# A change to a kernel

A Trainium2 kernel in raw Bass. Each change is traced through the code before it is run; then its result is given, and at the end why.

## The inputs

From the reference program:

~~~python
D_MODEL = 2048
BATCH = 1
SEQ = 256
DEPTH = 2
N_A = DEPTH // 2
N_B = DEPTH - N_A
EXPAND = 2
D_INNER = EXPAND * D_MODEL
SSM_HEAD_DIM = 64
N_SSM_HEADS = D_INNER // SSM_HEAD_DIM
D_STATE = 128
N_GROUPS = 8
HEADS_PER_GROUP = N_SSM_HEADS // N_GROUPS
CONV_W = 4
CONV_DIM = D_INNER + 2 * N_GROUPS * D_STATE
IN_DIM = D_INNER + CONV_DIM + N_SSM_HEADS
CHUNK = 128
DIFF_HEAD_DIM = 64
N_DIFF_HEADS = D_MODEL // (2 * DIFF_HEAD_DIM)
Q_BLOCK = 128
NUM_BUCKETS = 32
MAX_DISTANCE = 128
D_FF = 4 * D_MODEL
NORM_EPS = 1e-6
kernel_name = "yoco_mamba2_diffattn_block"
~~~

The reference program's inputs, by name, type and shape:

~~~text
x: float32 [1, 256, 2048]
a_in_proj: float32 [1, 2048, 10304]
a_conv_w: float32 [1, 4, 6144]
a_conv_b: float32 [1, 6144]
a_dt_bias: float32 [1, 64]
a_A_log: float32 [1, 64]
a_D: float32 [1, 64]
a_gate_norm_w: float32 [1, 4096]
a_out_proj: float32 [1, 4096, 2048]
kv_norm_w: float32 [2048]
w_k: float32 [2048, 2048]
w_v: float32 [2048, 2048]
rel_bias: float32 [32, 16]
b_w_q: float32 [1, 2048, 2048]
b_lambda_q1: float32 [1, 64]
b_lambda_k1: float32 [1, 64]
b_lambda_q2: float32 [1, 64]
b_lambda_k2: float32 [1, 64]
b_subln_w: float32 [1, 128]
b_out_proj: float32 [1, 2048, 2048]
norm_pre_mix: float32 [2, 2048]
norm_post_mix: float32 [2, 2048]
norm_pre_mlp: float32 [2, 2048]
norm_post_mlp: float32 [2, 2048]
mlp_w1: float32 [2, 2048, 8192]
mlp_w2: float32 [2, 8192, 2048]
~~~

## The kernel

This version passes the check below. Parts that the changes do not touch are left out, as marked.

~~~python
from contextlib import ExitStack
import numpy as np
import concourse.bass as bass
from concourse import mybir
F32 = mybir.dt.float32
F32R = mybir.dt.float32r
I32 = mybir.dt.int32
BF16 = mybir.dt.bfloat16
ALU = mybir.AluOpType
ACT = mybir.ActivationFunctionType
AX = mybir.AxisListType.X
P = 128
D = 2048
S = 256
MT = S // P
DI = 2 * D
G = 8
R = 8
# ... lines 19 to 27 left out
HG = 4
# ... lines 29 to 31 left out
BLK = 512
KT = D // P
NT = D // BLK
PIECES = 4
# ... lines 36 to 91 left out
    def __init__(self, slabs, blocks, before, per_block=1):
# ... lines 93 to 115 left out
class Tally:
    def __init__(self, engine, sem):
        self.engine, self.sem, self.base, self.k, self.at = engine, sem, 0, 0, 0
    def mark(self, ins):
        ins.then_inc(self.sem, 1)
        self.k += 1
    def wait(self, back=0):
        self.engine.wait_ge(self.sem, self.at + self.k - back)
# ... lines 124 to 130 left out
def column_bcast(ap, n):
    return ap.unsqueeze(2).to_broadcast([ap.shape[0], ap.shape[1], n])
def piece(n):
    return slice(n * D // PIECES, (n + 1) * D // PIECES)
def build(nc, w, out):
# ... lines 136 to 175 left out
    with ctx:
        def sb(name, shape, dt=F32, stack=ctx):
            return stack.enter_context(nc.sbuf_tensor(name, shape, dt))
        rooms = {}
        def halves(name, shape, phase, stack=ctx):
            n = shape[1] * shape[2]
            room = stack.enter_context(nc.sbuf_tensor(name, [P, 2 * n + phase // 4], F32R, align_bytes=UNIT))
            rooms[name] = room
            return [room[:, phase // 4 + i * n:phase // 4 + (i + 1) * n].rearrange("p (k n) -> p k n", k=shape[1])
# ... lines 185 to 209 left out
        junk = sb("junk", [P, 2 * MT, BLK], BF16)
# ... lines 211 to 216 left out
        part = sb("part", [P, MT, NT + 2 + PIECES])
        ssy, ssh = part[:, :, 0:NT + 1], part[:, :, NT + 2:]
# ... lines 219 to 227 left out
        def mb(name, shape, dt=F32):
            return sb(name, shape, dt, mem)
# ... lines 230 to 282 left out
        cum_dram = nc.dram_tensor("cum_scratch", [NH, S], F32, kind="Internal").ap()
        bias_dram = nc.dram_tensor("bias_scratch", [HEADS, P + S], F32, kind="Internal").ap()
# ... lines 285 to 287 left out
        x_in = [sem(f"x_in{n}") for n in range(PIECES)]
# ... lines 289 to 295 left out
        y_sq, yw_ready, h_new, h_sq, rms_ready = sem("y_sq"), sem("yw_ready"), sem("h_new"), sem("h_sq"), sem("rms_ready")
# ... lines 297 to 325 left out
        def _(sp):
            def load(s, src, tiles):
                free = sp.lower_val(s.n + 1 - RING if isinstance(s.n, int) else sp.snap(s.n + 1 - RING))
                dst = raw[:, s.raw, :].rearrange("p (t n) -> p t n", t=tiles)
                dma = sp.dma_start(dst, src.rearrange("(t p) n -> p t n", p=P))
# ... lines 331 to 346 left out
            def rows(dst, lo, vec):
                n = vec.shape[0] // P
                sp.dma_start(dst[lo:lo + n, :], vec.rearrange("(r c) -> r c", c=P)).then_inc(small_in, 16)
            for n in range(PIECES):
                src = w["x"][0, :, piece(n)]
                sp.dma_start(h[:, :, piece(n)], src.rearrange("(t p) n -> p t n", p=P)).then_inc(x_in[n], 16)
# ... lines 353 to 407 left out
        def _(pool):
# ... lines 409 to 412 left out
            chain.mark(g_.memset(ident[:, :], 0.0))
            chain.mark(g_.memset(causal[:, :], 1.0))
            chain.wait()
# ... lines 416 to 419 left out
            pool.wait_ge(x_in[PIECES - 1], 16)
# ... lines 421 to 432 left out
            chain.mark(last)
            chain.wait()
# ... lines 435 to 443 left out
            def sum_squares(g):
                pool.wait_ge(g_sq, g)
                chain.mark(g_.tensor_tensor(out=zs[:, 0:2, :], in0=zs[:, 0:2, :], in1=zs[:, 2:4, :], op=ALU.add))
                chain.wait()
                g_.tensor_tensor(out=zs[:, 0, :], in0=zs[:, 0, :], in1=zs[:, 1, :], op=ALU.add).then_inc(g_added, 1)
            def group(g):
                if above(g):
                    pool.wait_ge(silu_done, 2 * g)
                for lo, n, at0 in ((0, 4, g * 4), (4, 1, 32 + g), (5, 1, 40 + g)):
                    for tp in range(TAPS + 1):
                        col = P * (1 + tp // 2) + 48 * (tp % 2)
                        last = g_.tensor_copy(cpar[:, tp, lo:lo + n], par[:, bass.ds(col + at0, n)])
                last.then_inc(cpar_ready, 1)
                if above(g):
                    pool.wait_ge(ecb_ready, g)
                else:
                    pool.wait_ge(expd_ready, 1)
                g_.tensor_copy(gcum[:, :, :], cum[:, :, bass.ds(g * R, R)]).then_inc(gcum_ready, 1)
                if not above(g):
                    pool.wait_ge(cumt_ready, 1)
                    pool.dma_start(cum_dram, cumt[0:NH, :]).then_inc(cum_out, 16)
                    pool.wait_ge(cum_out, 16)
                src = cum_dram[bass.ds(g * R, R), :].rearrange("r s -> (r s)").partition_broadcast(P)
                pool.dma_start(cumb[:, :, :].rearrange("p r s -> p (r s)"), src).then_inc(cumb_in, 16)
                if above(g):
                    sum_squares(g)
                pool.wait_ge(xs_ready, g + 1)
                if above(g):
                    pool.wait_ge(h_ready, g)
                chain.mark(g_.tensor_copy(gpar[:, :], par[:, bass.ds(80 + g * 4, 4)]))
                for c in range(MT):
                    last = g_.tensor_tensor(
                        out=xd[:, c, :].rearrange("p (r d) -> p r d", r=R), in0=xs[:, c, :].rearrange("p (r d) -> p r d", r=R),
                        in1=column_bcast(dt[:, c, bass.ds(g * R, R)], PD), op=ALU.mult)
                    chain.mark(last)
                    if c == 0:
                        chain.wait()
                        g_.tensor_tensor(out=xe[:, :].rearrange("p (r d) -> p r d", r=R),
                                         in0=xd[:, 0, :].rearrange("p (r d) -> p r d", r=R),
                                         in1=column_bcast(todend[:, bass.ds(g * R, R)], PD),
                                         op=ALU.mult).then_inc(xe_ready, 1)
                g_.tensor_tensor(out=yg[:, :, :], in0=conv[:, 0:4, :], in1=column_bcast(dcol[:, bass.ds(g * 4, 4)], S),
                                 op=ALU.mult).then_inc(pool_ready, 1)
            pool.wait_ge(par_ready, 2)
            group(0)
            pool.dma_start(postw[:, :], w["norm_post_mix"][0].partition_broadcast(P)).then_inc(postw_in, 16)
            zero_y(0)
            with pool.Fori(0, G - 1) as t:
                chain.enter(t, 4)
                group(t + 1)
            chain.leave(G - 1, 4)
            sum_squares(G)
            next_postw(1, w["norm_post_mlp"][0])
            zero_y(1)
            next_postw(2, w["norm_post_mix"][1])
            def tab_load(g):
                src = bass.AP(tensor=bias_dram.tensor, offset=g * (HG * (P + S)) + 1,
                              ap=[[1, P], [P + S, HG], [1, S]])
                pool.dma_start(tab[:, :, :], src).then_inc(tab_in, 16)
            pool.wait_ge(bias_out, 16)
            pool.wait_ge(h_new, 2 * H_STEPS)
            tab_load(0)
            zero_y(2)
            with pool.Fori(0, QG - 1) as t:
                pool.wait_ge(lg_ready, HG * (t + 1))
                tab_load(t + 1)
            next_postw(3, w["norm_post_mlp"][1])
            zero_y(3)
            pool.wait_ge(postw_in, 16 * 4)
            for nt in range(2):
                cols = slice(nt * BLK, (nt + 1) * BLK)
                pool.wait_ge(y_sq, Y_SUMS * 3 + nt + 1)
                g_.tensor_tensor(out=y[:, 0, cols], in0=y[:, 0, cols], in1=postw[:, cols], op=ALU.mult).then_inc(end_first, 1)
        @block.scalar
        def _(act):
            chain = Tally(act, act_chain)
            sc = nc.scalar
            def split(s, lo=0):
                act.wait_ge(raw_in[s.raw], s.arrived)
                if isinstance(s.n, int) and s.n >= FIRST_HELD:
                    act.wait_ge(slab_used, s.n - 2 * LEAD + 1)
                elif above(s.n, LEAD - 1):
                    act.wait_ge(slab_used, s.n - LEAD + 1)
                sc.activation(slot_of(s, lo)[0], raw_of(s), ACT.Copy).then_inc(hi_ready, 1)
            def square_sum(slot, src, dst, done):
                sc.activation(junk[:, slot, 0:src.shape[-1]], src, ACT.Square, accum_out=dst).then_inc(done, 1)
            def h_squares(r, p):
                act.wait_ge(h_new, H_STEPS * (r - 1) + MT * (p + 3))
                if p >= 2:
                    act.wait_ge(h_sq, MT * PIECES * r + MT * (p - 1))
                for t in range(MT):
                    square_sum(MT * (p % 2) + t, h[:, t, piece(p)], ssh[:, t, p:p + 1], h_sq)
            def x_tile(r, i, j, dst, col):
                k = 2 * i + j
                return sc.activation(dst[:, k, :], ps[:, TURN_BANKS[r][i][j], j * S:(j + 1) * S], ACT.Copy,
                                     scale=par[:, col + k:col + k + 1])
            def x_half(r, i, dst, col, done):
                act.wait_ge(xt_done, KT // 2 * r + i + 1)
                x_tile(r, i, 0, dst, col)
                x_tile(r, i, 1, dst, col).then_inc(done, 1)
            def x_halves(r, tiles, col):
                for i in tiles:
                    x_half(r, i, xhi, col, x_hi)
            def xk_half(i):
                act.wait_ge(x_lo, KT + i + 1)
                x_tile(2, i, 0, khi, 64)
                x_tile(2, i, 1, khi, 64).then_inc(xk_hi, 1)
            def x_first(r, col):
                act.wait_ge(xt_first, r)
                x_tile(r, 0, 0, xhi, col).then_inc(x_first_hi, 1)
                act.wait_ge(xt_done, KT // 2 * r + 1)
                x_tile(r, 0, 1, xhi, col).then_inc(x_hi, 1)
            def spread_rs(r):
                act.wait_ge(rs_spread, r)
                sc.activation(rs_row[:, :], ps[:, SPREAD_BANK[r], 0:S], ACT.Copy).then_inc(rs_row_ready, 1)
            def output_norm(ph, r, i):
                added = NT * (ph.block0 + ph.blocks - 1)
                if i == 1:
                    root_table()
                for nt in {2: (0,), 4: (1,), 6: (2,)}.get(i, ()):
                    act.wait_ge(acc_added, added + nt + 1)
                    for t in range(MT):
                        square_sum(MT * (nt % 2) + t, y[:, t, nt * BLK:(nt + 1) * BLK], ssy[:, t, nt:nt + 1], y_sq)
                if i < 7:
                    return
                for n, (t, lo, hi) in enumerate(LAST_PARTS):
                    if n < 2:
                        act.wait_ge(part_added, 2 * r + n + 1)
                    else:
                        act.wait_ge(acc_added, added + NT)
                    sc.activation(junk[:, MT + t, lo:hi], y[:, t, (NT - 1) * BLK + lo:(NT - 1) * BLK + hi], ACT.Square,
                                  accum_out=ssy[:, t, NT - 1 + n // 2:NT + n // 2]).then_inc(y_sq, 1)
                take_root(sum_y, r + 2)
            def block_hi(dst):
                for f in range(4):
                    last = sc.activation(dst[:, f, :], yg[:, f, :], ACT.Copy, scale=gpar[:, f:f + 1])
                last.then_inc(b_hi, 1)
            def root_table():
                sc.activation(spare[:, :], part[:, 0, NT + 1:NT + 2], ACT.Sqrt)
            def take_root(total, count):
                act.wait_ge(summed, count)
                sc.activation(root, total, ACT.Sqrt, scale=1.0 / D).then_inc(rooted, 1)
            act.wait_ge(rows_cleared, 2)
            act.dma_start(par_rows[0:32, 0, :], w["norm_pre_mix"].rearrange("l (r c) -> (l r) c", c=P)).then_inc(norm_in, 16)
            root_table()
            for p in range(PIECES):
# ... lines 590 to 596 stand in the diff
            take_root(sum_h, 1)
            act.wait_ge(par_ready, 1)
            def scale_x(n):
                lo, hi = X_PIECES[n]
                act.wait_ge(x_scaled[1], MT)
                for t in range(MT):
                    sc.activation(y[:, t, lo:hi], h[:, t, lo:hi], ACT.Copy, scale=rsh[:, t:t + 1]).then_inc(x_scaled[n], 1)
            split(mix.slab(0))
            x_halves(0, (0, 1), 0)
            split(mix.slab(1))
            scale_x(2)
            split(mix.slab(2))
            x_halves(0, (2, 3), 0)
            split(mix.slab(3))
            scale_x(3)
            scale_x(4)
            def first_step(unit, i):
                if unit == "xs" and i < 2:
                    x_halves(0, ((4,), (5, 6, 7))[i], 0)
                if (unit, i) == ("xs", 5):
                    act.wait_ge(par_t, 2)
                    sc.activation(par[:, 32:], ps[:, 2, 32:], ACT.Copy).then_inc(par_ready, 1)
                    act.wait_ge(dt_v, 1)
                    sc.activation(tmp[:, 1, :, :], tmp[:, 0, :, :], ACT.Exp, scale=-1.0)
                    sc.activation(hd[:, 1, :], hd[:, 1, :], ACT.Exp).then_inc(dt_e, 1)
                    act.wait_ge(dt_l, 1)
                    sc.activation(tmp[:, 3, :, :], tmp[:, 2, :, :], ACT.Ln).then_inc(dt_e, 1)
                if (unit, i) == ("xs", 6):
                    act.wait_ge(par_ready, 2)
                    sc.mul(subw[:, :], par[:, 112:113], 1.0 - LAMBDA_INIT).then_inc(subw_ready, 1)
                if (unit, i) == ("bc", 1):
                    act.wait_ge(cum_ready, 1)
                    sc.activation(todend[:, :], todend[:, :], ACT.Exp).then_inc(expd_ready, 1)
                    act.wait_ge(lam_ready, 1)
                    sc.activation(neglam[:, 2:4], neglam[:, 0:2], ACT.Exp).then_inc(lam_e, 1)
            def mix_step(first, g, unit, i):
                z_first = first or is_last(g, G)
                group = g + 1 if unit == "acc" else g
                last_group = is_last(g, G)
                if first:
                    first_step(unit, i)
                if ((unit, i) == ("xs", 1) and not first) or ((unit, i) == ("acc", 1) and last_group):
                    act.wait_ge(gated, group)
                    sc.activation(zs[:, :, :], yg[:, :, :], ACT.Square).then_inc(g_sq, 1)
                if ((unit, i) == ("xs", 2) and not first) or ((unit, i) == ("acc", 2) and last_group):
                    block_hi(last_b[0] if unit == "acc" else bhi[0])
                if (unit, i) == ("xs", 7):
                    if not first:
                        act.wait_ge(silu_done, 2 * g)
                    for b in range(2):
                        sc.activation(pre[:, 2 * b:2 * b + 2, TAPS - 1:], ps[:, b, :].rearrange("p (f s) -> p f s", f=2),
                                      ACT.Copy).then_inc(pre_ready, 1)
                if (unit, i) == ("bc", 3):
                    sc.activation(pre[:, 4:6, TAPS - 1:], ps[:, 2, :].rearrange("p (f s) -> p f s", f=2),
                                  ACT.Copy).then_inc(pre_ready, 1)
                    act.wait_ge(conv_done, 2 * g + 1)
                    for f in range(4):
                        last = sc.activation(conv[:, f, :], conv[:, f, :], ACT.Silu, bias=cpar[:, TAPS, f:f + 1])
                    last.then_inc(silu_done, 1)
                if (unit, i) == SILU_BC[z_first]:
                    act.wait_ge(conv_done, 2 * g + 2)
                    for f in range(4, 6):
                        last = sc.activation(conv[:, f, :], conv[:, f, :], ACT.Silu, bias=cpar[:, TAPS, f:f + 1])
                    last.then_inc(silu_done, 1)
                if (unit, i) == DECAY[z_first]:
                    act.wait_ge(seg_done, g + 1)
                    for c in range(MT):
                        sc.activation(m[:, c, :, :], m[:, c, :, :], ACT.Exp).then_inc(decay_done, 1)
                    for half in range(2):
                        rows = slice(half * PD, (half + 1) * PD)
                        last = sc.activation(ecb[rows, :, :], cumb[rows, half::2, P:], ACT.Exp)
                    last.then_inc(ecb_ready, 1)
                if (unit, i) == SPREAD[z_first]:
                    act.wait_ge(spread_done, 2 * g + 1)
                    for c in range(MT):
                        last = sc.activation(xs[:, c, :], ps[:, c, :], ACT.Copy)
                    last.then_inc(xs_ready, 1)
                if (unit, i) == ("z", 7):
                    sc.activation(zs[:, :, :].rearrange("p (b f) s -> p b (f s)", b=2), ps[:, 3:5, :], ACT.Silu).then_inc(zs_ready, 1)
            def steps(ph, first_k, order, body, t=0, per=0, urgent=False, early=None):
                for k, (unit, i) in enumerate(order):
# ... lines 678 to 696 left out
            def mlp(ph, r, col):
                x_first(r, col)
                h_squares(r, 0)
                def low_sums(unit, i, s, b):
                    if i == 7 and unit in UP_BLOCK:
                        act.wait_ge(slab_used, s.used)
                        act.wait_ge(h_ready, ph.features(b + UP_BLOCK[unit] - 1))
                        sc.activation(relu[:, :, :].rearrange("p n (f s) -> p (n f) s", f=2), ps[:, 0:4, S:],
                                      ACT.Copy).then_inc(u_low, 1)
                def up(which, b):
                    act.wait_ge(u_ready, 2 * (8 * (r - 1) + b + 1))
                    for n in range(2):
                        last = sc.activation(bhi[which][:, 2 * n:2 * n + 2, :].rearrange("p f s -> p (f s)"),
                                             relu[:, n, :], ACT.Square)
# ... lines 711 to 733 left out
                for n, (t, nt, lo, hi) in enumerate(END_PARTS):
# ... lines 735 to 738 left out
                    square_sum(n % (2 * MT), y[:, t, nt * BLK + lo:nt * BLK + hi], ssy[:, t, col:col + 1], y_sq)
                    if n == 0:
                        root_table()
                    if n in (NT - 1, len(END_PARTS) - 1):
                        act.wait_ge(summed, r + 2 + t)
                        sc.activation(root[:, t:t + 1], sum_y[:, t:t + 1], ACT.Sqrt, scale=1.0 / D).then_inc(rooted, 1)
            mlp(mlp0, 1, 32)
            def attend(j, p, plan=USUAL_PLAN):
                for i in range(HG):
                    n = HG * p + i
                    if j == plan.logits[i] + 1:
                        act.wait_ge(lg_ready, n + 1)
                        for c in range(2):
                            sc.activation(lg[i % 2][:, c, 0:S], lg[i % 2][:, c, 0:S], ACT.Exp,
                                          bias=nmax[i % 2][:, c:c + 1], accum_out=psum_[i % 2][:, c:c + 1])
                            last = sc.activation(lg[i % 2][:, c, S:], lg[i % 2][:, c, S:], ACT.Exp,
                                                 bias=nmax[i % 2][:, 2 + c:3 + c], accum_out=psum_[i % 2][:, 2 + c:3 + c])
                        last.then_inc(ex_ready, 1)
                    if j == plan.turn_weights[i]:
                        act.wait_ge(at_t, n + 1)
                        sc.activation(att_t[:, :], ps[:, plan.weights_bank, 0:S + P], ACT.Copy).then_inc(at_copied, 1)
                    if j == plan.out[i]:
                        act.wait_ge(o_done, n + 1)
                        for c in range(MT):
                            square_sum(c, ps[:, plan.out_bank, c * P:(c + 1) * P], ssa[:, i, c:c + 1], o_sq)
                    if j == plan.turn_out[i]:
                        act.wait_ge(ot_done, n + 1)
                        sc.activation(att_b[p][0][:, i, :], ps[:, plan.turned_banks[i], 0:S], ACT.Copy, scale=subw[:, :]).then_inc(b_hi, 1)
            def att_step(first, g, unit, i):
# ... lines 768 to 775 left out
                if (unit, i) == ("k", 7 if first else 0):
                    sc.activation(qt[:, :, :].rearrange("p f s -> p (f s)"), ps[:, 0:2, :].rearrange("p b n -> p (b n)"),
# ... lines 778 to 782 left out
                if i == 7 and unit == "v":
                    for t in range(MT):
                        last = sc.activation(v[:, t, :], ps[:, 5 + t, :], ACT.Copy, scale=rsh[:, t:t + 1])
# ... lines 786 to 795 left out
            for n, (bank, lo, hi) in enumerate(END_TURNED):
                act.wait_ge(end_done, n + 1)
                sc.activation(h[:, 1, lo:hi], ps[:, bank, 0:hi - lo], ACT.Copy).then_inc(end_copied, 1)
# ... lines 799 to 801 left out
        def _(dve):
# ... lines 803 to 809 left out
            def link(ins):
                chain.mark(ins)
                chain.wait()
            def inverse_rms(dst, src, n, eps, halves=range(MT)):
                def each(ins):
                    for t in halves:
                        chain.wait(back=len(halves) - 1)
                        chain.mark(ins(slice(t, t + 1)))
                def times_square(out, scale):
                    each(lambda c: ve.scalar_tensor_tensor(out=out[:, c], in0=dst[:, c], scalar=scale[:, c], in1=dst[:, c],
                                                           op0=ALU.mult, op1=ALU.mult))
                def plus_times(out, a, plus, b):
                    each(lambda c: ve.scalar_tensor_tensor(out=out[:, c], in0=a[:, c], scalar=plus, in1=b[:, c],
                                                           op0=ALU.add, op1=ALU.mult))
                ts = slice(halves[0], halves[-1] + 1)
                for out, by in ((rs_x, 1.0), (rs_h, -SEED_SLOPE), (rs_k, CUBIC)):
                    chain.mark(ve.tensor_scalar(out[:, ts], src[:, ts], by / n, by * eps, ALU.mult, ALU.add))
                chain.wait(back=2)
                chain.mark(ve.tensor_scalar(dst[:, ts].bitcast(I32), rs_x[:, ts].bitcast(I32), -0.5, float(SEED_BITS),
                                            ALU.mult, ALU.add))
                chain.wait()
                times_square(rs_a, rs_h)
                plus_times(dst, rs_a, SEED_SLOPE * SEED_PLUS, dst)
                times_square(rs_a, rs_k)
                plus_times(rs_a, rs_a, -1.25 / CUBIC, rs_a)
                plus_times(dst, rs_a, 1.875, dst)
                chain.wait()
            def inverse_by_root(dst, total, sums, count, halves=range(MT)):
# ... lines 838 to 840 left out
                chain.mark(ve.tensor_scalar(rs_h[:, ts], total[:, ts], -0.5 / D, None, ALU.mult))
                dve.wait_ge(rooted, count)
                link(ve.reciprocal(rs_x[:, ts], root[:, ts]))
                for t in halves:
                    c = slice(t, t + 1)
                    chain.mark(ve.scalar_tensor_tensor(out=rs_a[:, c], in0=rs_x[:, c], scalar=rs_h[:, c], in1=rs_x[:, c],
                                                       op0=ALU.mult, op1=ALU.mult))
                chain.wait()
                link(ve.scalar_tensor_tensor(out=dst[:, ts], in0=rs_a[:, ts], scalar=1.5, in1=rs_x[:, ts], op0=ALU.add, op1=ALU.mult))
            def diagonal(rs, done):
                for t in range(MT):
                    ve.tensor_scalar(diag[:, t, :], ident[:, :], rs[:, t:t + 1], None, ALU.mult).then_inc(done, 1)
# ... lines 853 to 875 left out
            def add_output(ph, b, i, banks=OUT_BANKS):
# ... lines 877 to 881 left out
                if ph is mix:
                    for t in range(MT):
                        last = ve.scalar_tensor_tensor(out=cols[:, t, :], in0=ps[:, bank + t, :], scalar=rsg[:, t:t + 1],
                                                       in1=cols[:, t, :], op0=ALU.mult, op1=ALU.add)
                    last.then_inc(acc_added, 1)
                    return
                ve.tensor_tensor(out=cols, in0=cols, in1=ps[:, bank:bank + 2, :], op=ALU.add).then_inc(acc_added, 1)
            def inverse_rms_of_h(r):
                dve.wait_ge(h_sq, MT * PIECES * (r + 1))
                link(ve.reduce_sum(sum_h, ssh, AX))
# ... lines 892 to 907 left out
            def weigh_y(r, nt, halves=range(MT)):
# ... lines 909 to 912 left out
                ins = ve.tensor_tensor(out=y[:, ts, cols], in0=y[:, ts, cols],
# ... lines 914 to 916 left out
            def last_output(ph, r, i):
# ... lines 918 to 920 left out
                for n, (t, lo, hi) in enumerate(LAST_PARTS):
# ... lines 922 to 926 left out
                    if ph is mix:
                        ins = ve.scalar_tensor_tensor(out=cols, in0=total, scalar=rsg[:, t:t + 1], in1=cols,
                                                      op0=ALU.mult, op1=ALU.add)
                    else:
                        ins = ve.tensor_tensor(out=cols, in0=cols, in1=total, op=ALU.add)
# ... lines 932 to 935 left out
            def residual(r, n):
                lo, hi = H_PIECES[n]
                dve.wait_ge(yw_ready, NT * r + lo // BLK + 1)
                for t in range(MT):
                    ve.scalar_tensor_tensor(out=h[:, t, lo:hi], in0=y[:, t, lo:hi], scalar=rsy[:, t:t + 1],
                                            in1=h[:, t, lo:hi], op0=ALU.mult, op1=ALU.add).then_inc(h_new, 1)
# ... lines 942 to 946 left out
                y_factor(r, 2)
                residual(r, 0)
                residual(r, 1)
                dve.wait_ge(x_first_hi, r + 1)
                x_tile(r + 1, 0, 0, xhi, xlo, col).then_inc(x_first_lo, 1)
                dve.wait_ge(x_hi, KT // 2 * (r + 1) + 1)
                x_tile(r + 1, 0, 1, xhi, xlo, col).then_inc(x_lo, 1)
                residual(r, 2)
                if ph is att:
                    xk_halves((0,))
                    split(ph.slab(2))
                    residual(r, 3)
                    x_halves(r + 1, (1,), col)
                    split(ph.slab(3))
                    xk_halves((1,))
                    return
                split(ph.slab(2))
                residual(r, 3)
                x_halves(r + 1, (1,), col)
                weigh_y(r, 2, (1,))
                split(ph.slab(3))
            def end_add(n):
                t, nt, lo, hi = END_PARTS[n]
                cols = y[:, t, nt * BLK + lo:nt * BLK + hi]
                dve.wait_ge(end_part, n + 1)
                ve.tensor_tensor(out=cols, in0=cols, in1=ps[:, END_PART_BANKS[n], lo:hi], op=ALU.add).then_inc(end_added, 1)
            def end_weigh(n):
                t, nt, lo, hi = END_PARTS[n]
                cols = slice(nt * BLK + lo, nt * BLK + hi)
                dve.wait_ge(y_sq, Y_SUMS * 3 + n + 1)
                ve.tensor_tensor(out=y[:, t, cols], in0=y[:, t, cols], in1=postw[:, cols], op=ALU.mult).then_inc(end_weighed, 1)
            def end_factor(t):
                dve.wait_ge(y_sq, Y_SUMS * 3 + (Y_SUMS if t else NT))
                inverse_by_root(rsy, sum_y, ssy_and_eps, 5 + t, (t,))
            def end_residual(n, weighed, count):
                t, nt, lo, hi = END_PARTS[n]
                cols = slice(nt * BLK + lo, nt * BLK + hi)
                dve.wait_ge(weighed, count)
                ve.scalar_tensor_tensor(out=h[:, t, cols], in0=y[:, t, cols], scalar=rsy[:, t:t + 1], in1=h[:, t, cols],
                                        op0=ALU.mult, op1=ALU.add).then_inc(end_h, 1)
            def last_norm():
                dve.wait_ge(postw_in, 16 * 4)
                dve.wait_ge(acc_added, NT * (mlp1.block0 + mlp1.blocks - 1))
                end_add(0)
                end_add(1)
                end_add(2)
                end_weigh(2)
                end_add(3)
                end_factor(0)
                end_weigh(3)
                end_residual(0, end_first, 1)
                end_add(4)
                end_residual(1, end_first, 2)
                end_weigh(4)
                end_residual(2, end_weighed, 1)
                end_add(5)
                end_residual(3, end_weighed, 2)
                end_add(6)
                end_weigh(5)
                end_add(7)
                end_weigh(6)
                end_add(8)
                end_weigh(7)
                end_factor(1)
                ve.tensor_scalar(diag[:, 1, :], ident[:, :], rsy[:, 1:2], None, ALU.mult).then_inc(end_diag, 1)
                end_residual(4, end_weighed, 3)
                end_weigh(8)
                end_residual(5, end_weighed, 4)
                end_residual(8, end_weighed, 7)
            def block_lo(hi, lo):
                for f in range(4):
                    last = ve.scalar_tensor_tensor(out=lo[:, f, :], in0=yg[:, f, :], scalar=gpar[:, f:f + 1],
                                                   in1=hi[:, f, :].bitcast(F32), op0=ALU.mult, op1=ALU.subtract)
                last.then_inc(h_ready, 1)
            def gate_factor(g):
                dve.wait_ge(g_summed, g)
                ve.tensor_copy(ssg, ps[:, 7, 0:MT]).then_inc(sums_read, 1)
                dve.wait_ge(sums_read, g)
                inverse_rms(rsg, ssg, BLK, 1e-5)
            chain.mark(ve.memset(ssy[:, 0, NT:], 0.0))
# ... lines 1027 to 1032 stand in the diff
                lo, hi = X_PIECES[n]
                for t in range(MT):
                    ve.tensor_scalar(y[:, t, lo:hi], h[:, t, lo:hi], rsh[:, t:t + 1], None, ALU.mult).then_inc(x_scaled[n], 1)
            dve.wait_ge(par_ready, 1)
            split(mix.slab(0))
            x_halves(0, (0, 1), 0)
            split(mix.slab(1))
            split(mix.slab(2))
            x_halves(0, (2, 3), 0)
            split(mix.slab(3))
            def lambdas():
                dve.wait_ge(lam_in, 64)
                for i in range(2):
                    link(ve.tensor_tensor(out=lamv[:, 2 * i, :], in0=lamv[:, 2 * i, :], in1=lamv[:, 2 * i + 1, :], op=ALU.mult))
                    last = ve.reduce_sum(neglam[:, i:i + 1], lamv[:, 2 * i, :], AX)
                last.then_inc(lam_ready, 1)
            def time_steps():
                dve.wait_ge(heads_in, 48)
                dve.wait_ge(dt_done, 1)
                parts = ps[:, 7, 0:4 * NH].rearrange("p (c q n) -> p c q n", c=MT, q=2)
                link(ve.tensor_tensor(out=dt[:, :, :], in0=parts[:, :, 1, :],
                                      in1=hd[:, 0, :].unsqueeze(1).to_broadcast([P, MT, NH]), op=ALU.add))
                link(ve.tensor_tensor(out=dt[:, :, :], in0=dt[:, :, :], in1=parts[:, :, 0, :], op=ALU.add))
                link(ve.tensor_scalar(tmp[:, 0, :, :], dt[:, :, :], -1.0, None, ALU.mult))
                ve.tensor_tensor(out=tmp[:, 0, :, :], in0=tmp[:, 0, :, :], in1=dt[:, :, :], op=ALU.max).then_inc(dt_v, 1)
                link(ve.tensor_scalar(dt[:, :, :], dt[:, :, :], 0.0, None, ALU.max))
                for half in range(2):
                    rows = slice(half * PD, (half + 1) * PD)
                    ve.tensor_copy(dcol[rows, :], hd[rows, 2, half::2])
                dve.wait_ge(dt_e, 1)
                ve.tensor_scalar(tmp[:, 2, :, :], tmp[:, 1, :, :], 1.0, None, ALU.add).then_inc(dt_l, 1)
                dve.wait_ge(dt_l, 1)
                link(ve.tensor_scalar(tmp[:, 0, :, :], tmp[:, 2, :, :], 1.0, None, ALU.is_equal))
                link(ve.scalar_tensor_tensor(out=da[:, :, :], in0=tmp[:, 2, :, :], scalar=-1.0,
                                             in1=tmp[:, 0, :, :], op0=ALU.add, op1=ALU.add))
                link(ve.reciprocal(da[:, :, :], da[:, :, :]))
                link(ve.tensor_tensor(out=da[:, :, :], in0=da[:, :, :], in1=tmp[:, 1, :, :], op=ALU.mult))
                dve.wait_ge(dt_e, 2)
                link(ve.tensor_tensor(out=tmp[:, 3, :, :], in0=tmp[:, 3, :, :], in1=tmp[:, 0, :, :], op=ALU.add))
                link(ve.tensor_tensor(out=tmp[:, 3, :, :], in0=tmp[:, 3, :, :], in1=da[:, :, :], op=ALU.mult))
                link(ve.tensor_tensor(out=dt[:, :, :], in0=dt[:, :, :], in1=tmp[:, 3, :, :], op=ALU.add))
                ve.scalar_tensor_tensor(out=da[:, :, :], in0=dt[:, :, :], scalar=-1.0,
                                        in1=hd[:, 1, :].unsqueeze(1).to_broadcast([P, MT, NH]),
                                        op0=ALU.mult, op1=ALU.mult).then_inc(da_ready, 1)
            def dt_out(unit, i):
                if unit == "dt":
                    dve.wait_ge(slab_used, mix.slab(5).used)
                    ve.tensor_copy(cumt[:, :], ps[:, 7, 0:S]).then_inc(dt_rows, 1)
            def first_step(unit, i):
                if unit == "xs" and i < 2:
                    x_halves(0, ((4,), (5, 6, 7))[i], 0)
                if (unit, i) == ("xs", 5):
                    time_steps()
                if (unit, i) == ("bc", 0):
                    mix_cum()
                    lambdas()
                if (unit, i) == ("bc", 1):
                    dve.wait_ge(cumt_done, 1)
                    ve.tensor_copy(cumt[0:NH, :], ps[0:NH, 7, 0:S]).then_inc(cumt_ready, 1)
                    convolve(True, 0, "xs")
                if (unit, i) == ("z", 0):
                    dve.wait_ge(lam_e, 1)
                    link(ve.tensor_tensor(out=neglam[:, 1:2], in0=neglam[:, 3:4], in1=neglam[:, 2:3], op=ALU.subtract))
                    link(ve.tensor_scalar(neglam[:, 0:1], neglam[:, 1:2], -LAMBDA_INIT, None, ALU.add))
            def mix_cum():
                dve.wait_ge(cum_done, 1)
                link(ve.tensor_copy(cum[:, :, :], ps[:, 7, 0:2 * NH].rearrange("p (c n) -> p c n", c=MT)))
                ve.tensor_tensor(out=todend[:, :], in0=ps[:, 7, 2 * NH:3 * NH], in1=cum[:, 0, :],
                                 op=ALU.subtract).then_inc(cum_ready, 1)
            def convolve(first, g, unit):
                lo, hi = (0, 4) if unit == "xs" else (4, 6)
                dve.wait_ge(cpar_ready, g + 1)
                dve.wait_ge(pre_ready, 3 * g + (2 if unit == "xs" else 3))
                if not first:
                    dve.wait_ge(spread_done, 2 * g)
                    dve.wait_ge(y_done, g)
                for f in range(lo, hi):
                    chain.mark(ve.tensor_scalar(conv[:, f, :], pre[:, f, 0:S], cpar[:, 0, f:f + 1], None, ALU.mult))
                for tap in range(1, TAPS):
                    for f in range(lo, hi):
                        chain.wait(back=hi - lo - 1)
                        ins = ve.scalar_tensor_tensor(
                            out=conv[:, f, :], in0=pre[:, f, tap:tap + S], scalar=cpar[:, tap, f:f + 1],
                            in1=conv[:, f, :], op0=ALU.mult, op1=ALU.add)
                        if (tap, f) == (TAPS - 1, hi - 1):
                            ins.then_inc(conv_done, 1)
                        else:
                            chain.mark(ins)
            def mix_step(first, g, unit, i):
# ... lines 1122 to 1157 left out
                if (unit, i) == ("z", 7):
# ... lines 1159 to 1163 left out
                    chain.mark(ve.tensor_tensor(out=carried, in0=ps[:, 2, :].rearrange("p (f i) -> p f i", f=4), in1=ecb,
                                                op=ALU.mult))
                    chain.mark(ve.tensor_tensor(out=by_bank, in0=by_bank, in1=ps[:, 5:7, :], op=ALU.add))
                    chain.wait()
                    link(ve.tensor_tensor(out=yg[:, :, P:], in0=yg[:, :, P:], in1=carried, op=ALU.add))
# ... lines 1169 to 1181 left out
            def mlp(ph, r, col):
                def unit_sums(which, b):
                    if above(b, 1):
                        dve.wait_ge(u_low, 14 * (r // 2) + b - 1)
                        link(ve.tensor_tensor(out=relu[:, :, :].rearrange("p n (f s) -> p (n f) s", f=2), in0=ps[:, 0:4, 0:S],
                                              in1=relu[:, :, :].rearrange("p n (f s) -> p (n f) s", f=2), op=ALU.add))
# ... lines 1188 to 1193 left out
                def unit_lo(which, b):
                    dve.wait_ge(u_ready, 2 * (8 * (r - 1) + b + 1))
                    for n in range(2):
                        chain.mark(ve.tensor_tensor(out=sq[:, n, :], in0=relu[:, n, :], in1=relu[:, n, :], op=ALU.mult))
                    dve.wait_ge(b_hi, ph.features(b))
                    for n in range(2):
                        chain.wait(back=1 - n)
# ... lines 1201 to 1250 left out
            def attend(j, p, plan=USUAL_PLAN):
                for i in range(HG):
                    n = HG * p + i
                    if j == plan.logits[i]:
# ... lines 1255 to 1258 left out
                        for t, cols, bias in ((1, slice(0, S), tab[:, i, ::-1]), (0, slice(S, S + P), tab[:, i, P - 1::-1])):
                            for c in range(2):
                                last = ve.scalar_tensor_tensor(out=l[:, c, cols], in0=ps[:, pair[c], cols], scalar=rs_q[:, t:t + 1],
                                                               in1=bias, op0=ALU.mult, op1=ALU.add)
                            chain.mark(last)
                        chain.wait(back=1)
                        ve.tensor_reduce(nmax[i % 2][:, 0:2], l[:, :, 0:S], AX, ALU.max, negate=True)
                        chain.wait()
                        ve.tensor_reduce(nmax[i % 2][:, 2:4], l[:, :, S:], AX, ALU.max, negate=True).then_inc(lg_ready, 1)
                    if j == plan.weigh[i]:
# ... lines 1269 to 1275 left out
                        for q, cols in enumerate((slice(0, S), slice(S, S + P))):
                            chain.mark(ve.tensor_scalar(l[:, 1, cols], l[:, 1, cols], rinv[:, 2 * q + 1:2 * q + 2], None,
                                                        ALU.mult))
                        for q, cols in enumerate((slice(0, S), slice(S, S + P))):
                            chain.wait(back=1 - q)
                            last = ve.scalar_tensor_tensor(out=a[:, cols], in0=l[:, 0, cols], scalar=rinv[:, 2 * q:2 * q + 1],
                                                           in1=l[:, 1, cols], op0=ALU.mult, op1=ALU.add)
# ... lines 1283 to 1334 left out
        def _(pe):
# ... lines 1336 to 1341 left out
            def slot(s, tiles, lo=0):
                return [t.rearrange("p (t n) -> p t n", t=tiles) for t in slot_of(s, lo)]
            def feature_major(s, i, banks, x, tiles=2, cols=BLK, half=0, last_i=7):
                pe.wait_ge(lo_ready, s.n + 1)
                wh, wl = slot(s, tiles)
                for f in range(cols // P):
                    for j in range(tiles):
                        k = i * tiles + j
                        dst = ps[:, banks[f // 2], (f % 2 + half) * S:(f % 2 + half + 1) * S]
                        c = slice(f * P, (f + 1) * P)
                        last = three(dst, (wh[:, j, c], wl[:, j, c]), (x[0][:, k, :], x[1][:, k, :]),
                                     start=(k == 0 and f % 2 + half == 0), stop=(i == last_i and j == tiles - 1))
                last.then_inc(slab_used, 1)
            def feature_major_wide(s, i):
                pe.wait_ge(lo_ready, s.n + 1)
                wh, wl = slot(s, 2)
# ... lines 1358 to 1366 left out
            def token_major(s, i, slabs, bank, x, tiles=2, cols=BLK, lo=0):
                pe.wait_ge(lo_ready, s.n + 1)
                wh, wl = slot(s, tiles, lo)
                for t in range(MT):
                    for j in range(tiles):
                        k = i * tiles + j
                        c = slice(t * P, (t + 1) * P)
                        if cols == BLK:
                            dst, start = ps[:, bank + t, :], k == 0
                        else:
                            dst, start = ps[:, bank, t * cols:(t + 1) * cols], k == 0 and t == 0
                        last = three(dst, (x[0][:, k, c], x[1][:, k, c]), (wh[:, j, :], wl[:, j, :]),
                                     start=start, stop=(i == slabs - 1 and j == tiles - 1))
                last.then_inc(slab_used, 1)
            def last_slabs(ph, s, i, x):
                pe.wait_ge(lo_ready, s.n + 1)
                wh, wl = slot(s, 2)
# ... lines 1384 to 1424 left out
            def high_first(s, i, turns=()):
                pe.wait_ge(hi_ready, s.n + 1)
                wh, wl = slot(s, 2)
# ... lines 1428 to 1457 left out
            def first_slab(r, s):
                transpose_x(r, 0)
                pe.wait_ge(lo_ready, s.n + 1)
                wh, wl = slot(s, 2)
# ... lines 1462 to 1487 left out
            for n in range(2):
                pe.wait_ge(h_sq, MT * (PIECES - 2 + n))
# ... lines 1490 to 1732 left out
            def end_output(n):
# ... lines 1734 to 1738 left out
                for i in range(2):
                    s = mlp1.slab(END_K + 2 * nt + i)
                    pe.wait_ge(lo_ready, s.n + 1)
                    wh, wl = slot(s, 2)
# ... lines 1743 to 1763 left out
def kernel(**inputs):
# ... lines 1765 to 1768 left out
    for name in INPUTS:
        arrays[name] = np.ascontiguousarray(inputs[name])
        aps[name] = nc.dram_tensor(name, arrays[name].shape, mybir.dt.from_np(arrays[name].dtype),
# ... lines 1772 to 1775 left out
~~~

## The check

Each version is built for the chip and then run in the instruction-level simulator with its race detector on. The run must end, and the outputs must be finite and agree with the reference within bounds. A version can fail by a data race, a semaphore race, a deadlock, NaN or inf, wrong values, a read of memory that it has not written, or a refusal by the build. The simulator fills memory that was never written with NaN and refuses most reads of bytes that still belong to an earlier tile. The race detector takes semaphore waits and drains, with what follows from them, as order. Queue order serves between TensorE's matmuls and transposes, except in the row-tile case below; on another engine it does not order a compute instruction's write after an earlier compute instruction's read, whatever the distance. It also counts as data races, when nothing orders them, two engines on one PSUM bank and 32-partition quadrant, reads included; two matmuls from different row tiles of one tiling mode into one bank and quadrant; and two Pool instructions in which different Q7 cores both read or both write the same 16 partitions, the cores being counted from each operand's start partition. A wait on an engine's compute instruction covers its earlier compute instructions. Most reads of SBUF or PSUM bytes last written under another tensor's name are refused, padding included.

## Change 1, to the kernel above

~~~diff
--- before.py
+++ after.py
@@ -590,7 +590,7 @@
                 act.wait_ge(x_in[p], 16)
                 if p >= 2:
                     act.wait_ge(h_sq, MT * (p - 1))
-                for t in range(MT):
+                for t in range(MT if p < 2 else 1):
                     square_sum(MT * (p % 2) + t, h[:, t, piece(p)], ssh[:, t, p:p + 1], h_sq)
             act.wait_ge(par_t, 1)
             sc.activation(par[:, 0:32], ps[:, 2, 0:32], ACT.Copy).then_inc(par_ready, 1)
@@ -1027,6 +1027,11 @@
             ve.memset(part[:, :, NT + 1:NT + 2], 1e-6 * D).then_inc(rows_cleared, 1)
             ve.memset(par_rows[:, :, :], 0.0).then_inc(rows_cleared, 1)
             dve.wait_ge(rows_cleared, 1)
+            for p in range(2, PIECES):
+                dve.wait_ge(x_in[p], 16)
+                dve.wait_ge(h_sq, MT * (p - 1))
+                ve.tensor_tensor_reduce(out=junk[:, MT * (p % 2) + 1, :], in0=h[:, 1, piece(p)], in1=h[:, 1, piece(p)], scale=1.0,
+                                        scalar=0.0, op0=ALU.mult, op1=ALU.add, accum_out=ssh[:, 1, p:p + 1]).then_inc(h_sq, 1)
             dve.wait_ge(h_sq, MT * PIECES)
             inverse_by_root(rsh, sum_h, ssh_and_eps, 1)
             for n in range(2):
~~~

### Trace

1. The hunks.
 - ACT prologue, `for t in range(MT if p < 2 else 1)`: for p = 2, 3 ScalarE drops its t = 1 square. This touches `junk` slots 1 and 3, `ssh[:, 1, 2]`, `ssh[:, 1, 3]` and two `h_sq` increments.
 - DVE prologue: a loop over p = 2, 3 waits on `x_in[p]` and `h_sq`, then runs `ve.tensor_tensor_reduce` into `junk[:, MT * (p % 2) + 1, :]` and `ssh[:, 1, p:p + 1]`, with one `h_sq` increment each.

2. Does the total still close? MT = 2, PIECES = 4. ScalarE gives 2 + 2 + 1 + 1 = 6 and VectorE gives 1 + 1 = 2, so `dve.wait_ge(h_sq, MT * PIECES)` asks for 8 and gets 8. Later thresholds such as `MT * PIECES * r + MT * (p - 1)` keep their base. At 8 every increment has happened, so that wait is unambiguous.

3. Can it deadlock? ScalarE needs `rows_cleared` 2, which both VectorE memsets raise before the new loop. VectorE at p = 2 needs `x_in[2]` = 16 and `h_sq` ≥ 2, and ScalarE's p = 0 supplies that 2. At p = 3 it needs 4; ScalarE's p = 0 and p = 1 alone supply it. ScalarE at p = 3 also needs 4, from the same source. No cycle forms.

4. Are the operands legal? `piece(p)` is 512 columns wide and `junk` is [128, 4, 512] BF16, so shapes agree: slot 2 * 0 + 1 = 1 for p = 2, slot 3 for p = 3. Both inputs are the same SBUF slice of `h`, hence the same start quadrant, and the VectorE hang condition on differing quadrants does not arise. The accumulator column is an F32 element of `part`. The Trainium skill does not give this builder's signature; the printed operands show nothing improper. `h` pieces 2 and 3 are loaded before use through `x_in[p]`, so unwritten bytes are not read.

5. Which slots are reused? ScalarE p = 0 writes slots 0, 1; p = 1 writes 2, 3; p = 2 writes slot 0; p = 3 writes slot 2. VectorE writes slot 1 at p = 2 and slot 3 at p = 3. For slot 1, `dve.wait_ge(h_sq, 2)`: VectorE has not incremented yet, and ScalarE's p = 2 increment comes after its four earlier ones, so the value 2 means ScalarE's p = 0 pair. Slot 1 is ordered.

6. What does 4 mean for `dve.wait_ge(h_sq, MT * (p - 1))` at p = 3? VectorE's own p = 2 increment needs only 2 and `x_in[2]`. A legal order is ScalarE p = 0, t = 0 (1), t = 1 (2), ScalarE p = 1, t = 0 (3), VectorE p = 2 (4). The wait passes with ScalarE p = 1, t = 1 unfinished. That instruction writes `junk` slot 3, which VectorE then writes. The other order, four ScalarE increments, also reaches 4. So two different sets of increments meet one wait, and no line orders VectorE's p = 2 increment against ScalarE's p = 1 pair.

7. Does `x_in[2]` close it? It orders a DMA before both consumers, not ScalarE's p = 1 squares before VectorE's p = 2. DMA arrival time may make the bad order rare, but it is not a semaphore edge.

8. ScalarE's own wait at p = 3 also asks for 4. The value 4 implies at least three ScalarE increments, since VectorE can add only one before 4. Slot 2 was written by the third, so its data is safe. The wait itself is still satisfied by either mixture.

9. TensorE: `pe.wait_ge(h_sq, MT * (PIECES - 2 + n))` asks for 4 and 6. Before the change these were prefixes of one in-order producer. Now 4 may be 3 + 1, and 6 may be 5 + 1 or 4 + 2. What follows those waits is left out, so no data claim is made, but their meeting increments are likewise not fixed.

10. The `ssh` columns: VectorE writes `ssh[:, 1, 2]` and `ssh[:, 1, 3]` while ScalarE writes t = 0 columns, so bytes are disjoint. The sum after 8 sees both VectorE completions through the semaphore. Values would be right, `junk` being scratch.

11. Weighing: the count, operands and sums hold. The fault is the shared `h_sq`, raised by two unordered engines while intermediate values 4 and 6 are awaited. That ambiguity exists on every schedule, whereas the overlap on `junk` slot 3 is its consequence and depends on timing. The forecast is a semaphore race first, with a data race on slot 3 as the next candidate.

Verdict before the run: it fails with a semaphore race (chance of passing: 7 in 100).

### Result

The version failed with a semaphore race.

~~~text
SemaphoreRace: DVE (I-14916) increments semaphore 139:h_sq from 5 to 6 and is not ordered after PE (I-6946)'s wait for it >= 4, which can be met by Activation (I-1377) (incremented it to 3), Activation (I-1378) (incremented it to 4) and also by Activation (I-1377) (incremented it to 3) and this update: on hardware the wait may pass after either.
~~~

## Trying a fix

Step 9 found it: TensorE's wait for 4 can count I-1377's 3 plus I-14916, which must be VectorE's p = 2 update, since p = 3 waits for 4. Its 5 to 6 is merely the simulated order. Each piece's increments must follow all increments of earlier pieces, on both engines.

~~~diff
--- before.py
+++ after.py
@@ -590,5 +590,5 @@
                 act.wait_ge(x_in[p], 16)
                 if p >= 2:
-                    act.wait_ge(h_sq, MT * (p - 1))
+                    act.wait_ge(h_sq, MT * p)
                 for t in range(MT if p < 2 else 1):
                     square_sum(MT * (p % 2) + t, h[:, t, piece(p)], ssh[:, t, p:p + 1], h_sq)
@@ -1030,5 +1030,5 @@
             for p in range(2, PIECES):
                 dve.wait_ge(x_in[p], 16)
-                dve.wait_ge(h_sq, MT * (p - 1))
+                dve.wait_ge(h_sq, MT * p)
                 ve.tensor_tensor_reduce(out=junk[:, MT * (p % 2) + 1, :], in0=h[:, 1, piece(p)], in1=h[:, 1, piece(p)], scale=1.0,
                                         scalar=0.0, op0=ALU.mult, op1=ALU.add, accum_out=ssh[:, 1, p:p + 1]).then_inc(h_sq, 1)
~~~

Value 4 is now ScalarE's first four squares alone. Value 6 adds the p = 2 square of each engine, in either order, and both p = 3 squares wait for 6. The total remains 8, and slot 3 is ordered. ScalarE now waits for VectorE's p = 2, which needs only 4 and `x_in[2]`, so no cycle arises. A fault behind left-out lines remains the main risk. Chance of passing: 90 in 100.

The patched version passed the check.

The run confirms that no race on `h_sq` is reported and that the values stay in bounds; the patched version was not run on a chip. The patch cures the fault and keeps both squares on VectorE. It gives up overlap: ScalarE's p = 3 square now waits for VectorE's p = 2. ScalarE's p = 2 square also waits for its own p = 1 pair, which the fault did not call for, because the increments on one engine's compute instructions already come in order. "must follow" holds for this repair only; holding both VectorE increments until ScalarE's six would also give the waits for 4 and 6 one meaning each, though that was not run, and 6 would then no longer cover VectorE's p = 2 square.

## Why change 1 failed

For a wait for at least a count, an increment that it did not count is safe when it is ordered after the wait, or after the increments that the wait counted. The first condition is the one in the message; VectorE's p = 2 increment met neither.

Before the change ScalarE alone raised the counter in this prologue, which protected the same waits.

The message says hardware may pass the wait after either. Whether that spoils a result is unclear, because the work behind TensorE's wait is left out.

The trace in hindsight. The forecast was right, and steps 6 and 9 decided it. Step 9's list for 6, "5 + 1 or 4 + 2", is incomplete: 6 + 0 is possible too, since ScalarE's p = 3 square needs only 4. Step 9 also left open what TensorE does after the waits, as those lines are left out.

The overlap on `junk` slot 3 was not reported. The patched version does not have it: there VectorE's loop starts writing only after 4, which can only mean all four ScalarE squares of p = 0 and p = 1. The failing run settles the doubt about TensorE's wait for 4, but not about its wait for 6; in the patched version both have one meaning.

To carry over. When part of a counted series of instructions moves to another engine, check every intermediate wait on the shared semaphore, on all engines, and not only the final total: an unordered second producer can stand in for the increment that a wait was meant to see.
